# A change to a kernel

A Trainium2 kernel in Tile. Each change is traced through the code before it is run; then its result is given, and at the end why.

## The inputs

From the reference program:

~~~python
D_MODEL = 1024
BATCH = 1
SEQ = 256
DEPTH = 2
RET_HEADS = 4
RET_DK = 256
RET_DV = 512
RET_CHUNK = 128
MLA_HEADS = 8
MLA_NOPE = 128
MLA_ROPE = 64
MLA_V = 128
MLA_Q_RANK = 256
MLA_KV_RANK = 256
ATTN_Q_BLOCK = 128
MOBA_HEADS = 16
MOBA_DH = D_MODEL // MOBA_HEADS
MOBA_BLOCK = 256
MOBA_TOPK = 3
MOBA_Q_CHUNK = 32
ROPE_THETA = 10000.0
LN_EPS = 1e-5
RMS_EPS = 1e-6
NEG = -1e30
DN_ALPHA = (2.0 * DEPTH) ** 0.25
DN_BETA = (8.0 * DEPTH) ** -0.25
N_EVEN = (DEPTH + 1) // 2
N_ODD = DEPTH // 2
RET_W = RET_HEADS * RET_DV
MLA_W = MLA_HEADS * MLA_V
MOBA_W = MOBA_HEADS * MOBA_DH
EVEN_SPLITS = (RET_HEADS * RET_DK, RET_HEADS * RET_DK, RET_W, RET_W,
               MLA_Q_RANK, MLA_KV_RANK, MLA_ROPE, MLA_W)
EVEN_IN = sum(EVEN_SPLITS)
ODD_SPLITS = (MOBA_W, MOBA_W, MOBA_W, MOBA_W)
ODD_IN = sum(ODD_SPLITS)
kernel_name = "hybrid_retention_mla_moba_deepnorm"
_drawn_inputs = setup_inputs
def setup_inputs(seed: int = 0) -> dict:
    key = jax.random.key(seed)
    ks = jax.random.split(key, 16)
    f32 = jnp.float32
    nrm = lambda k, shape, fan_in, gain=1.0: jax.random.normal(k, shape, f32) * (gain * fan_in ** -0.5)
    x = jax.random.normal(ks[0], (BATCH, SEQ, D_MODEL), f32)
    offs = jax.random.randint(ks[1], (BATCH, 1), 0, 1024, dtype=jnp.int32)
    positions = (offs + jnp.arange(SEQ, dtype=jnp.int32)[None, :]).astype(jnp.int32)
    return {
        "x": x,
        "positions": positions,
        "w_in_even": nrm(ks[2], (N_EVEN, D_MODEL, EVEN_IN), D_MODEL),
        "q_norm_even": 1.0 + 0.02 * jax.random.normal(ks[3], (N_EVEN, MLA_Q_RANK), f32),
        "w_uq_even": nrm(ks[4], (N_EVEN, MLA_Q_RANK, MLA_HEADS * (MLA_NOPE + MLA_ROPE)), MLA_Q_RANK),
        "kv_norm_even": 1.0 + 0.02 * jax.random.normal(ks[5], (N_EVEN, MLA_KV_RANK), f32),
        "w_ukv_even": nrm(ks[6], (N_EVEN, MLA_KV_RANK, MLA_HEADS * (MLA_NOPE + MLA_V)), MLA_KV_RANK),
        "w_out_even": nrm(ks[7], (N_EVEN, RET_W + MLA_W, D_MODEL), RET_W + MLA_W, DN_BETA),
        "w_in_odd": nrm(ks[8], (N_ODD, D_MODEL, ODD_IN), D_MODEL),
        "w_out_odd": nrm(ks[9], (N_ODD, MOBA_W, D_MODEL), MOBA_W, DN_BETA),
        "ln_g": 1.0 + 0.02 * jax.random.normal(ks[10], (DEPTH, D_MODEL), f32),
        "ln_b": 0.02 * jax.random.normal(ks[11], (DEPTH, D_MODEL), f32),
    }
def setup_inputs(seed=0):
    import zlib
    import numpy as np
    out = dict(_drawn_inputs(seed))
    spreads = {}
    factors = {'q_norm_even': 8.0, 'w_uq_even': 2.955, 'kv_norm_even': 8.0}
    for name, (base, spread) in spreads.items():
        noise = np.random.default_rng([zlib.crc32(name.encode()), seed]).standard_normal(out[name].shape)
        drawn = base * np.exp(spread * noise) if base else spread * noise
        out[name] = __import__('jax').numpy.asarray(drawn.astype(out[name].dtype))
    for name, factor in factors.items():
        out[name] = (out[name] * factor).astype(out[name].dtype)
    return out
~~~

## The kernel

This version passes the check below. Parts that the changes do not touch are left out, as marked.

~~~python
import math
from contextlib import ExitStack
import numpy as np
import concourse.bass as bass
import concourse.tile as tile
from concourse import mybir
from concourse._compat import with_exitstack
F32 = mybir.dt.float32
F32R = mybir.dt.float32r
BF16 = mybir.dt.bfloat16
I32 = mybir.dt.int32
AF = mybir.ActivationFunctionType
OP = mybir.AluOpType
AX = mybir.AxisListType
P = 128
S = 256
NT = S // P
DM = 1024
KD = DM // P
RH, RDK, RDV = 4, 256, 512
MH, MN, MR, MV = 8, 128, 64, 128
CH, CD = 16, 64
LN_EPS = 1e-5
RMS_EPS = 1e-6
ALPHA = 4.0 ** 0.25
THETA = 10000.0
MAGIC = 12582912.0
# ... lines 28 to 33 stand in the diff
CPT = 3, 3, 4, 5
MRG = 1, 2, 2, 6
CSC = 3, 3, 3, 3
CAV = 4, 4, 4, 1
MSC = 2, 2, 2, 2
MPT = 5, 4, 3, 3
MAV = 3, 1, 3, 3
# ... lines 41 to 49 stand in the diff
    return list(range(a, a + n))
def _plan():
    units = {}
    def chunk(name, mat, ks, cols):
        units.setdefault(name, []).append((mat, ks, cols))
    def block(name, mat, cols, ks=_r(0, KD)):
        n = DM // len(cols)
        for i in range(0, len(ks), n):
            chunk(name, mat, ks[i:i + n], cols)
    mcols = _r(O_MQ, 256) + _r(O_MKR, 32), _r(O_MKV, 256) + _r(O_MKR + 32, 32)
    for k in range(KD):
        for cols in mcols if k == 0 else (mcols[0] + mcols[1],):
            chunk("m", "in0", [k], cols)
    order = []
    for r in range(RH):
        order += _r(4 * r, 4) + _r(16 + 2 * r, 2) if r % 2 == 0 else _r(16 + 2 * r, 2) + _r(4 * r, 4)
    for h in range(RH):
# ... lines 67 to 73 stand in the diff
            for j in range(2):
                for ks in (_r(0, 4), _r(4, 4)):
                    for o in (O_RV, O_RG):
                        chunk("w", "in0", ks, _r(o + h * RDV + 256 * j, 256))
        block("mg", "in0", _r(O_MG + 256 * h, 256))
        w = MN + MR
        a, b = 2 * h * w, (2 * h + 1) * w
        chunk("uq", "uq", [0, 1], _r(a, MN) + _r(b, MN))
        w = MN + MV
        a, b = 2 * h * w, (2 * h + 1) * w
        chunk("ukv", "ukv", [0, 1], _r(a, MN) + _r(b, MN) + _r(a + MN, MV) + _r(b + MN, MV))
    chunk("uqr", "uq", [0, 1], sum((_r(h * (MN + MR) + MN, MR) for h in range(MH)), []))
    for j in range(2):
        block("oa", "out0", _r(512 * j, 512), order[:12])
    block("ob", "out0", _r(0, DM), order[12:])
    for i in range(2):
# ... lines 90 to 96 left out
    return units, order
CHUNKS, OUT_ORDER = _plan()
WORDS = P * (KD * S + sum(len(ks) * len(cols) for u in CHUNKS.values() for _, ks, cols in u))
CST = {}
DEC = []
def _consts():
    parts, n = [], 0
    def add(name, a):
# ... lines 105 to 107 left out
        parts.append(np.asarray(a, np.float32))
    i = np.arange(P)
    add("ident", np.eye(P))
    add("mask", np.concatenate([np.zeros((P, P)), np.where(i[None, :] <= i[:, None], 0.0, -1e30)], 1))
    inv_r = np.float32(1.0) / np.power(np.float32(THETA), np.linspace(0.0, 1.0, RDK // 2, dtype=np.float32))
    add("inv_r", inv_r.astype(np.float32)[:, None])
    d = np.arange(0, MR, 2, dtype=np.float32) / np.float32(MR)
    inv = np.float32(1.0) / np.power(np.float32(THETA), d)
    add("inv", np.broadcast_to(inv.astype(np.float32)[None, :], (P, MR // 2)))
    q = np.arange(S)
    for h in range(RH):
        rel = (q[None, :] - i[:, None]).astype(np.float64)
        lg = math.log(1.0 - 2.0 ** (-5.0 - h))
        DEC.append(np.where(rel >= 0, np.exp(lg * np.maximum(rel, 0.0)), 0.0) * RDK ** -0.5)
    for name, width in (("gq", 2), ("gkv", 2), ("posn", NT), ("pos", S)):
        CST[name] = (n, n + width)
        n += width
    return np.ascontiguousarray(np.concatenate(parts, 1)), n
CONSTS, NCST = _consts()
DECAY = np.ascontiguousarray(np.stack(DEC, 1), np.float32)
@with_exitstack
def trunk(ctx, tc, stream, x, xt, lng, lnb, w, cst, dec, out):
    nc = tc.nc
    cp = ctx.enter_context(tc.tile_pool(name="const", bufs=1))
    wp = ctx.enter_context(tc.tile_pool(name="weights", bufs=1))
    even = ctx.enter_context(ExitStack())
# ... lines 134 to 151 stand in the diff
        tag = tag or name
        hi = pool.tile(shape, F32R, name=name + "_h", tag=tag + "_h", bufs=bufs)
# ... lines 154 to 169 stand in the diff
            stream.append((mat, ks, cols, extra))
            state["off"] += n * P
        nc.sync.dma_start(raw, bass.AP(tensor=w.tensor, offset=w.offset + at_off[key], ap=[[n, P], [1, n]]))
        return raw, n, ks, cols
    def load(name, tags=None, raw=None):
        raw, n, ks, cols = raw or fetch(name)
# ... lines 176 to 182 stand in the diff
    todo = []
    wino_steps = []
    def add(task, wait=1):
        todo.append([state["tick"] + wait, task])
    def tick():
        slot()
        state["due"] = state.get("due", 0) + RATE
        while state["due"] >= 10:
            state["due"] -= 10
            if wino_steps:
# ... lines 193 to 199 stand in the diff
        for entry in list(todo):
            if entry[0] > state["tick"]:
                continue
            try:
                with tc.issue_after(state["mm"].ins):
                    wait = next(entry[1])
            except StopIteration:
                todo.remove(entry)
                continue
            entry[0] = state["tick"] + (wait or 1)
            if wait:
                return
    def until(ready):
        while not ready():
            tick()
    halfpi = cp.tile([P, 1], F32, name="halfpi")
# ... lines 216 to 220 left out
    idle = wk.tile([P, 512], BF16, name="idle", tag="sd")
    nc.vector.memset(idle, 0.0)
    pidle = at("pidle")
    for _ in range(WARM):
        nc.tensor.matmul(pidle, idle[:, :P], idle, start=True, stop=True)
    xT_hi = cp.tile([P, KD, S], F32R, name="xT_hi")
    xT_lo = cp.tile([P, KD, S], F32R, name="xT_lo")
    def x_rows(k):
        return xT_hi[:, k, :], xT_lo[:, k, :]
    cs = cp.tile([P, NCST], F32, name="cs")
    def cc(name):
        a, b = CST[name]
        return cs[:, a:b]
    ident = cc("ident")
    mask = cc("mask")
    gqn, gkvn = cc("gq"), cc("gkv")
# ... lines 237 to 243 stand in the diff
        if i != 1:
            at_act = split_to(xT_hi[:, k, :], xT_lo[:, k, :], raw[:, :S])
            if k == 2:
                with tc.issue_after(at_act.ins):
                    nc.scalar.dma_start(cs, cst)
        wv = wsplit(raw[:, n - len(cols):], len(cols), None)
        for i2 in range(len(cols) // 288):
            j = max(i2, int(i == 1))
            for t in range(NT):
                mm3(pm[t][j][:, :288], x_rows(k), wv, lambda z: z[:, t * P:(t + 1) * P],
                    lambda z: z[:, i2 * 288:(i2 + 1) * 288], start=k == 0, stop=k == KD - 1)
    H2 = MR // 2
    cosr = wk.tile([P, S], F32, name="cosr")
    sinr = wk.tile([P, 2, S], F32, name="sinr")
    cosn = cp.tile([P, NT, H2], F32, name="cosn")
# ... lines 259 to 261 left out
    ang = wk.tile([P, 2 * S], F32, name="ang", tag="rot_a")[:, :na]
    rounds = wk.tile([P, 2 * S], F32, name="rounds", tag="rot_b")[:, :na]
    nc.vector.tensor_copy(posn, posn_i)
    for t in range(NT):
        nc.vector.tensor_scalar(ang[:, S + t * H2:S + (t + 1) * H2], cc("inv"), posn[:, t:t + 1], None, op0=OP.mult)
    nc.vector.tensor_copy(ang[:, :S], pos_i)
    nc.vector.tensor_scalar(ang[:, :S], ang[:, :S], cc("inv_r"), None, op0=OP.mult)
    nc.vector.tensor_scalar(rounds, ang, 1.0 / (2 * math.pi), MAGIC, op0=OP.mult, op1=OP.add)
    nc.vector.tensor_scalar(rounds, rounds, -MAGIC, None, op0=OP.add)
    rest = 2 * math.pi
    parts = []
    for bits in (2.0 ** -2, 2.0 ** -5, 2.0 ** -15, 2.0 ** -22):
        c = math.floor(rest / bits) * bits
        parts.append(c)
        rest -= c
    parts.append(rest)
    for c in parts:
        nc.vector.scalar_tensor_tensor(ang, rounds, -c, ang, op0=OP.mult, op1=OP.add)
    nc.vector.tensor_scalar(ang, ang, -PI_HI, PI_HI, op0=OP.max, op1=OP.min)
    nc.vector.scalar_tensor_tensor(rounds, ang, -1.0, ang, op0=OP.mult, op1=OP.max)
    angn, absn = [z[:, S:].rearrange("p (t d) -> p t d", t=NT) for z in (ang, rounds)]
    for cos, sin, z, za in ((cosn, [sinn[:, :, i, :] for i in range(2)], angn, absn),
                            (cosr, [sinr[:, i, :] for i in range(2)], ang[:, :S], rounds[:, :S])):
        for i, d in enumerate(sin):
            nc.scalar.activation(d, z, AF.Sin, scale=(1.0, -1.0)[i])
        nc.scalar.activation(cos, za, AF.Sin, bias=halfpi, scale=-1.0)
    def rope(src, t, nt, nh, dst, tag=None):
        b = wk.tile([P, nt * nh * MR], F32, name="rope_b", tag=tag or f"rope_b{nt * nh}")
        def v(z, d):
            return z.rearrange("p (t n d) -> p t n d", t=nt, d=d)
        c4 = cosn[:, t:t + nt, None, :].to_broadcast([P, nt, 2 * nh, H2])
        nc.vector.tensor_tensor(v(dst, H2), v(src, H2), c4, op=OP.mult)
# ... lines 294 to 300 stand in the diff
            pv = pt.rearrange("p (k s) -> p k s", k=2)
            for t in range(NT):
                for k in range(2):
                    nc.tensor.transpose(pv[:, k, t * P:(t + 1) * P], srcs[t][:, (d + k) * P:(d + k + 1) * P], ident)
            split_to(hi[:, d:d + 2, :], lo[:, d:d + 2, :], pv)
    lat = []
    got_qpe = []
    attended = []
    def latents():
        for j, g in ((0, gqn), (1, gkvn)):
            r = wk.tile([P, NT], F32, name=f"rms{j}")
            for t in range(NT):
                junk = wk.tile([P, 256], F32, name="junk", tag="og")
                nc.scalar.activation(junk, pm[t][j][:, :256], AF.Square, accum_out=r[:, t:t + 1])
            nc.vector.tensor_scalar(r, r, 1.0 / 256, RMS_EPS, op0=OP.mult, op1=OP.add)
            rs = wk.tile([P, NT], F32, name=f"rrms{j}")
            nc.gpsimd.tensor_tensor(rs, r, mhalf, op=OP.pow)
            nt = wk.tile([P, NT, 256], F32, name="latn", tag="rT_h", bufs=2)
            latn = [nt[:, t, :] for t in range(NT)]
            for t in range(NT):
                nc.scalar.activation(latn[t], pm[t][j][:, :256], AF.Copy, scale=rs[:, t:t + 1])
            lat.append((latn, g))
        mks = []
        for t in range(NT):
            mk = wk.tile([P, MR], F32, name="mk", tag="mk", bufs=2)
            for j in range(2):
                nc.vector.tensor_copy(mk[:, j * H2:(j + 1) * H2], pm[t][j][:, 256:288])
            mks.append(mk)
        yield LAT1
        both = [wk.tile([P, 4, S], F32R, name="lat_" + e, tag="lat_" + e) for e in "hl"]
        for j in range(2):
            latn, g = lat[j]
            pt = at("pt")
# ... lines 334 to 337 left out
            hi, lo = [z[:, 2 * j:2 * j + 2, :] for z in both]
            for k in range(2):
                nc.scalar.activation(hi[:, k, :], pv[:, k, :], AF.Copy, scale=g[:, k:k + 1])
                nc.vector.scalar_tensor_tensor(lo[:, k, :], pv[:, k, :], g[:, k:k + 1],
                                               hi[:, k, :].bitcast(F32), op0=OP.mult, op1=OP.subtract)
            lat[j] = (hi, lo)
        kds = []
        for t in range(NT):
            kd = wk.tile([P, 2, MR], F32, name="kd", tag="kd", bufs=2)
            rope(mks[t], t, 1, 1, kd[:, 0, :])
            nc.vector.tensor_copy(kd[:, 1, :], kd[:, 0, :])
            kds.append(kd)
        yield LAT2
        pk = at("pk")
        for t in range(NT):
            nc.tensor.transpose(pk[:, t * P:(t + 1) * P], kds[t].rearrange("p a d -> p (a d)"), ident)
        lat.append(split(pk[:, :S], [P, S], "kpe"))
        yield 1
    def block_proj(name, lhs, tiles, nk=KD, ready=None):
        done = 0
        while done < nk:
            ks, wv = load(name)
            for i, k in enumerate(ks):
                if ready:
                    until(lambda: ready(done))
                for t in range(NT):
                    mm3(tiles[t], lhs(k), wv, lambda z: z[:, t * P:(t + 1) * P], lambda z: z[:, i, :],
                        start=done == 0, stop=done == nk - 1)
                done += 1
            tick()
    def blockT_proj(name, o):
        ov = o.rearrange("p (c s) -> p c s", c=2)
        for _ in range(2):
            ks, wv = load(name)
            for i, k in enumerate(ks):
                for c in range(2):
                    mm3(ov[:, c, :], wv, x_rows(k), lambda z: z[:, i, c * P:(c + 1) * P], lambda z: z,
                        start=k == 0 and c == 0, stop=k == KD - 1)
            tick()
# ... lines 377 to 383 stand in the diff
        nc.vector.bn_aggr(mv, stats)
        r = wk.tile([P, 2], F32, name="rstd", tag="rstd", bufs=4)
        sc = 4.0 if half else 1.0
        nc.vector.tensor_scalar(r[:, 1:2], mv[:, 1:2], eps, sc, op0=OP.add, op1=OP.mult)
        nc.gpsimd.tensor_tensor(r[:, 0:1], r[:, 1:2], mhalf[:, :1], op=OP.pow)
        nc.vector.scalar_tensor_tensor(r[:, 1:2], mv[:, 0:1], -1.0, r[:, 0:1], op0=OP.mult, op1=OP.mult)
        return r
# ... lines 391 to 397 stand in the diff
            ks, wv = load("qk")
            for i, k in enumerate(ks):
                for c in range(4):
                    mm3(v4[c // 2][:, c % 2, :], wv, x_rows(k), lambda z: z[:, i, c * P:(c + 1) * P],
                        lambda z: z, start=k == 0 and c % 2 == 0, stop=k == KD - 1)
            tick()
        qkT = []
        until(lambda: "scored" in prev)
        both = [wk.tile([P, 4, S], F32R, name="rqk_" + e, tag="rqk_" + e) for e in "hl"]
        for n, p in enumerate(v4):
            a = wk.tile([P, 2, S], F32, name="rot_a", tag="rot_a")
            b = wk.tile([P, 2, S], F32, name="rot_b", tag="rot_b")
            nc.vector.tensor_tensor(a, p, cosr[:, None, :].to_broadcast([P, 2, S]), op=OP.mult)
            nc.vector.tensor_tensor(b, p, sinr, op=OP.mult)
            nc.vector.tensor_tensor(a, a, b[:, ::-1, :], op=OP.add)
            qkT.append([z[:, 2 * n:2 * n + 2, :] for z in both])
            split_to(*qkT[n], a)
        qT, kT = qkT
        def scores():
            while "o" not in prev:
                yield 0
            got["scored"] = True
            pst = at("pst")
            for c in range(2):
                mm3(pst[:, :S], kT, qT, lambda z: z[:, c, :P], lambda z: z[:, c, :], start=c == 0, stop=c == 1)
            for c in range(2):
                mm3(pst[:, S:S + P], kT, qT, lambda z: z[:, c, P:], lambda z: z[:, c, P:], stop=c == 1)
            sd = wk.tile([P, S + P], F32, name="sd", tag="sd")
            nc.vector.tensor_tensor(sd[:, :S], pst[:, :S], decay, op=OP.mult)
            nc.vector.tensor_tensor(sd[:, S:], pst[:, S:S + P], decay[:, :P], op=OP.mult)
            got["sT"] = split(sd, [P, S + P], "sT")
            yield 1
        add(scores(), SCO[h])
    def values(h, got, prev):
        while "v" not in got or "sT" not in got or "merged" not in prev:
            yield 0
        sT, v = got["sT"], got["v"]
        po = [at("po") for t in range(NT)]
# ... lines 436 to 439 left out
        for t in range(NT):
            st = wk.tile([P, 6], F32, name="st", tag="st", bufs=2)
            nc.vector.bn_stats(st, po[t])
            r = rstd_of(st, LN_EPS, True)
            o = wk.tile([P, RDV], F32, name="ro", tag="ro", bufs=2)
            nc.scalar.activation(o, po[t], AF.Identity, scale=r[:, 0:1], bias=r[:, 1:2])
            got["o"].append(o)
        yield 1
    def merge(h, got):
        while "o" not in got or h > 1 and "room" not in state:
            yield 0
        for t in range(NT):
            nc.vector.tensor_tensor(got["o"][t], got["o"][t], got["g"][t], op=OP.mult)
        yield MRG[h]
        hi = wk.tile([P, 4, S], F32R, name=f"rT{h}_h", tag="rT_h", bufs=2)
        lo = wk.tile([P, 4, S], F32R, name=f"rT{h}_l", tag="rT_l", bufs=2)
        transposed(got["o"], 4, hi, lo)
        for i in range(4):
            catT[4 * h + i] = (hi[:, i, :], lo[:, i, :])
        got["merged"] = True
        yield 1
    def values_gate(h, got, prev):
        pvv = [pp("pv") for t in range(NT)]
        block_proj("v", x_rows, pvv)
        vh = wk.tile([P, NT, RDV], F32R, name="rv_h", tag="rv_h")
        vl = wk.tile([P, NT, RDV], F32R, name="rv_l", tag="rv_l")
        for t in range(NT):
            split_to(vh[:, t, :], vl[:, t, :], pvv[t])
        got["v"] = [(vh[:, t, :], vl[:, t, :]) for t in range(NT)]
        add(values(h, got, prev), VAL[h])
        pg = [pp("pg") for t in range(NT)]
# ... lines 471 to 496 stand in the diff
            yield 0
        vh = wk.tile([P, NT, RDV], F32R, name="rv_h", tag="rv_h")
        vl = wk.tile([P, NT, RDV], F32R, name="rv_l", tag="rv_l")
        while "merged" not in prev:
            yield 0
        g = [wk.tile([P, RDV], F32, name="rgate", tag="rgate", bufs=2) for t in range(NT)]
        def product(o, xs, b, first, last):
            hi, lo = [z.rearrange("p (k c) -> p k c", c=256) for z in wsplit(b, DM, None)]
            for k in range(4):
# ... lines 506 to 522 stand in the diff
            yield 1
            get(2)
            product(of, xa[0][1], raws[2], False, True)
            get(1)
            get(3)
            plus(raws[0], raws[1])
            vt = wk.tile([P, 256], F32, name="vt", tag="vt")
            c11 = wk.tile([P, 256], F32, name="c11", tag="c11")
            nc.scalar.activation(c11, of, AF.Copy)
            nc.vector.tensor_tensor(vt, oa, c11, op=OP.add)
            split_to(vh[:, 0, sl], vl[:, 0, sl], vt)
            plus(raws[1], raws[3])
            plus(raws[3], raws[0])
            yield 1
            product(oa, mz, raws[3], False, False)
            u2 = wk.tile([P, 256], F32, name="u2", tag="u2")
            nc.scalar.activation(u2, oa, AF.Copy)
            plus(raws[2], raws[3])
            yield 1
            product(oe, s1, raws[0], True, False)
            ec = wk.tile([P, 256], F32, name="ec", tag="c11")
# ... lines 544 to 550 stand in the diff
            if j:
                got["v"] = [(vh[:, t, :], vl[:, t, :]) for t in range(NT)]
                add(values(h, got, prev), VAL[h])
            yield 1
# ... lines 555 to 566 stand in the diff
    def softmax(sc, scale, tag, pb):
        nh = len(sc)
        prob = wk.tile([P, nh, 3 * P], F32, name="prob", tag="prob", bufs=pb)
        nm = wk.tile([P, 2, nh], F32, name=tag + "_m", tag=tag + "_m", bufs=3)
        sm = wk.tile([P, 2, nh], F32, name=tag + "_s", tag=tag + "_s", bufs=3)
        parts = ((0, P), (P, P + S))
        for j in range(nh):
            for i, (a, b) in enumerate(parts):
                neg = wk.tile([P, S], F32, name="neg", tag="neg", bufs=2)
                nc.vector.tensor_tensor_reduce(out=neg[:, :b - a], in0=sc[j][:, a:b], in1=mask[:, S - b + a:],
                                               scale=-scale, scalar=3e38, op0=OP.add, op1=OP.min,
                                               accum_out=nm[:, i, j:j + 1])
                nc.scalar.activation(prob[:, j, a:b], neg[:, :b - a], AF.Exp, bias=nm[:, i, j:j + 1], scale=-1.0,
                                     accum_out=sm[:, i, j:j + 1])
        rinv = wk.tile([P, 2, nh], F32, name=tag + "_i", tag=tag + "_i", bufs=3)
        nc.vector.tensor_scalar(sm, sm, 2.0, None, op0=OP.mult)
        nc.vector.reciprocal(rinv, sm)
        for j in range(nh):
            for i, (a, b) in enumerate(parts):
                nc.scalar.activation(prob[:, j, a:b], prob[:, j, a:b], AF.Copy, scale=rinv[:, i, j:j + 1])
# ... lines 587 to 597 left out
    def prob_T(prob, j, tag, bufs):
        pt = at("ppt")
        for b in range(3):
            nc.tensor.transpose(pt[:, b * P:(b + 1) * P], prob[:, j, b * P:(b + 1) * P], ident)
        return split(pt[:, :3 * P], [P, 3 * P], tag, bufs=bufs)
# ... lines 603 to 605 left out
    def rotary_queries():
        _, wv = load("uqr")
        pr = [pp("pr") for t in range(NT)]
# ... lines 609 to 613 left out
        for t in range(NT):
            z = wk.tile([P, MH * MR], F32, name="qr", tag="ro", bufs=2)
            rope(pr[t], t, 1, MH, z, "rot_b")
            qr.append(z)
        hi, lo = [wk.tile([P, MH // 2, S], F32R, name="qpe_" + e) for e in "hl"]
        lat.append((hi, lo))
        def later():
            while 3 not in catT:
                yield 0
            transposed(qr, MH // 2, hi, lo)
            got_qpe.append(1)
            yield 1
        add(later(), QR)
        tick()
    def mla(p):
        until(lambda: p == 0 or p - 1 in attended)
        qlat, kvlat, kpe, qpe = lat
        pg = pp("pmg")
        blockT_proj("mg", pg)
        sg = gate(pg, [P, 512], "mgate", 1)
        both = [wk.tile([P, 4, S], F32R, name="mqk_" + e, tag="mqk_" + e) for e in "hl"]
        def nope(wv, l, n):
            pn = pp("pn")
# ... lines 637 to 641 left out
            hi, lo = [z[:, 2 * n:2 * n + 2, :] for z in both]
            split_to(hi, lo, pv)
            return hi, lo
        _, uq = load("uq")
        qn = nope(uq, qlat, 0)
        tick()
        _, ukv = load("ukv")
        kn = nope(ukv, kvlat, 1)
        pvv = pp("pvv")
# ... lines 651 to 654 left out
        v = split(pvv.rearrange("p (t c) -> p t c", t=NT), [P, NT, 256], "mv")
        tick()
        def attend():
            while not got_qpe:
                yield 0
            sc = [at("sc") for a in range(2)]
# ... lines 661 to 664 left out
            yield MPT[p]
            pTs = [prob_T(prob, a, "pT", 2) for a in range(2)]
            yield MAV[p]
            po = at("pom")
# ... lines 669 to 672 left out
            nc.vector.tensor_tensor(og, pov, sg.rearrange("p (a s) -> p a s", a=2), op=OP.mult)
            hi, lo = split(og, [P, 2, S], f"mT{p}", tag="mT", bufs=2)
            for i in range(2):
                catT[16 + 2 * p + i] = (hi[:, i, :], lo[:, i, :])
            attended.append(p)
            yield 1
        add(attend(), MSC[p])
    def out_proj(name, ks, src, last, between, pieces, spare=(), nxt=""):
        acc = [[(a, b, (pp if a % 512 == 0 else at)("acc")) for a, b in pieces[t]] for t in range(NT)]
        def part(n, wv, t, cols=None):
            for a, b, o in [cols] if cols else acc[t]:
                mm3(o[:, :b - a], src[ks[n]], wv, lambda z: z[:, t * P:(t + 1) * P],
                    lambda z: z[:, 0, a:b], start=n == 0, stop=n == len(ks) - 1)
        n0 = len(ks) - last
        early = [load(name)[1] for _ in range(3)]
        for t in range(NT):
            for n in range(3):
                until(lambda: ks[n] in src)
                part(n, early[n], t)
                tick()
        for n in range(3, n0):
            _, wv = load(name)
            until(lambda: ks[n] in src)
            for t in range(NT):
                part(n, wv, t)
            tick()
        held = [load(name, spare[i] if i < len(spare) else None)[1] for i in range(last)]
        ahead = [(n, load(n)) for n in nxt]
        for cols in acc[0]:
            for n in range(last):
                until(lambda: ks[n0 + n] in src)
                part(n0 + n, held[n], 0, cols)
                tick()
        assert not todo
        turns = between(0, acc[0])
        for cols in acc[1]:
            for n in range(last):
                if turns and cols is acc[1][-1] and n >= last - 2:
# ... lines 711 to 713 left out
    def layer_norm(y, acc, alpha, g, b, square, after):
        n = len(acc)
        parts = [slice(a, e) for a, e, _ in acc]
        r = wk.tile([P, 2], F32, name="lr", tag="lr", bufs=2)
        mv = wk.tile([P, 2], F32, name="lmv", tag="lmv", bufs=2)
        def total(j, sl, **kw):
            if "normed" in state:
                with tc.issue_after(state.pop("normed").ins):
                    return total(j, sl, **kw)
            nc.vector.scalar_tensor_tensor(y[:, sl], y[:, sl], alpha, acc[j][2][:, :sl.stop - sl.start],
                                           op0=OP.mult, op1=OP.add, **kw)
        if square:
            sm = wk.tile([P, n + 1], F32, name="lsm", tag="lst", bufs=2)
            for j, sl in enumerate(parts):
                total(j, sl, accum_out=sm[:, j:j + 1])
            nc.vector.tensor_tensor(sm[:, 0:1], sm[:, 0:1], sm[:, 1:2], op=OP.add)
            nc.vector.tensor_scalar(mv[:, 0:1], sm[:, 0:1], 1.0 / DM, None, op0=OP.mult)
            nc.vector.tensor_scalar(mv[:, 1:2], sm[:, 0:1], -1.0 / DM, None, op0=OP.mult)
            sq = wk.tile([P, DM], F32, name="lsq", tag="lsq")
            nc.scalar.activation(sq, y, AF.Square, bias=mv[:, 1:2], accum_out=sm[:, n:n + 1])
            nc.vector.tensor_scalar(r[:, 1:2], sm[:, n:n + 1], 1.0 / DM, LN_EPS, op0=OP.mult, op1=OP.add)
        else:
            st = wk.tile([P, n, 6], F32, name="lst", tag="lst", bufs=2)
            for j, sl in enumerate(parts):
                total(j, sl)
                nc.vector.bn_stats(st[:, j, :], y[:, sl])
            nc.vector.bn_aggr(mv, st)
            nc.vector.tensor_scalar(r[:, 1:2], mv[:, 1:2], LN_EPS, None, op0=OP.add)
        nc.gpsimd.tensor_tensor(r[:, 0:1], r[:, 1:2], mhalf[:, :1], op=OP.pow)
        for sl in parts[:2]:
            nc.vector.scalar_tensor_tensor(y[:, sl], y[:, sl], mv[:, 0:1], g[:, sl], op0=OP.subtract, op1=OP.mult)
        for j, sl in enumerate(parts):
            if j > 1:
                nc.vector.scalar_tensor_tensor(y[:, sl], y[:, sl], mv[:, 0:1], g[:, sl], op0=OP.subtract, op1=OP.mult)
            state["normed"] = nc.vector.scalar_tensor_tensor(y[:, sl], y[:, sl], r[:, 0:1], b[:, sl],
                                                             op0=OP.mult, op1=OP.add)
            if after:
                after(j, sl)
    def affine_rows(layer, tags):
        pair = []
        for src, tag in zip((lng, lnb), tags):
            tl = wk.tile([P, DM], F32, name=f"{tag}_ln{layer}", tag=tag)
            nc.scalar.dma_start(tl, bass.AP(tensor=src.tensor, offset=src.offset + layer * DM, ap=[[0, P], [1, DM]]))
            pair.append(tl)
        return pair
# ... lines 759 to 776 stand in the diff
        block_proj("oa", lambda k: catT[k], pa, 12, lambda i: OUT_ORDER[i] in catT)
        for t in range(NT):
# ... lines 779 to 789 stand in the diff
            d = 4 * j
            pt = at("pt")
            pv = pt.rearrange("p (k s) -> p k s", k=4)
            for i in range(4):
                nc.tensor.transpose(pv[:, i, :], xn[t][:, (d + i) * P:(d + i + 1) * P], ident)
            sl = (slice(None), slice(d, d + 4), slice(t * P, (t + 1) * P))
            state["turned"] = split_to(xT_hi[sl], xT_lo[sl], pv)
        layer_norm(xn[t], acc, 1.0, *rows, False, None)
        return [lambda: turn(0), lambda: turn(1)]
    held, turns = out_proj("ob", OUT_ORDER[12:], catT, TAIL, after_even, [((0, 512), (512, 1024))] * 2,
             [[n + e for e in ("_h", "_l")] for n in ("rqk", "mqk", "lat", "qpe")], ["cv"] * HOLD)
    even.close()
    wk = ctx.enter_context(tc.tile_pool(name="odd", bufs=1))
    rows = affine_rows(1, ("lng", "lnb"))
    oT = {}
# ... lines 805 to 809 left out
    def tables():
        pt = at("pt")
# ... lines 812 to 815 left out
        nc.scalar.activation(cost, pt[:, :S], AF.Copy)
        for i in range(2):
            nc.scalar.activation(sint[:, i, :], pt[:, S:], AF.Copy, scale=(1.0, -1.0)[i])
# ... lines 819 to 827 left out
    def attend_odd(q, qT, kT, v, got):
        st = {}
        def first():
            sc = [at("sc") for a in range(4)]
# ... lines 832 to 837 left out
        def third():
            for d in range(2):
                po = at("poc")
# ... lines 841 to 844 left out
                og = wk.tile([P, S], F32, name="cog", tag="og", bufs=2)
                for a in range(2):
                    rs = slice(a * CD, (a + 1) * CD)
                    nc.vector.tensor_tensor(og[rs, :], pov[:CD, a, :], got["g"][rs, d * S:(d + 1) * S], op=OP.mult)
                oT[2 * q + d] = split(og, [P, S], f"oT{2 * q + d}")
        first()
        yield CPT[q]
        second()
        yield CAV[q]
        while "g" not in got:
            yield 0
        third()
        yield 1
    vs = []
    for i in range(2):
        vs.append([pp("pvo") for t in range(NT)])
# ... lines 861 to 864 left out
    for t in range(NT):
        for n, (_, (ks, wv)) in enumerate(held):
# ... lines 867 to 872 left out
    for n in range(len(held), 8):
        if "turned" in state:
            with tc.issue_after(state.pop("turned").ins):
# ... lines 876 to 880 left out
        tick()
    for i in range(2):
        hi, lo = [wk.tile([P, NT, 512], F32R, name=f"cv{i}_{e}") for e in "hl"]
        for t in range(NT):
            split_to(hi[:, t, :], lo[:, t, :], vs[i][t])
        values.append((hi, lo))
    def rotated(n):
        pj = pp("pj")
        blockT_proj("c" + n, pj)
        pv = pj.rearrange("p (c s) -> p c s", c=2)
        a = wk.tile([P, 2, S], F32, name="rot_a", tag="rot_a")
        b = wk.tile([P, 2, S], F32, name="rot_b", tag="rot_b")
        nc.vector.tensor_tensor(a, pv, cost[:, None, :].to_broadcast([P, 2, S]), op=OP.mult)
        nc.vector.tensor_tensor(b, pv, sint, op=OP.mult)
        nc.vector.tensor_tensor(a, a, b[:, ::-1, :], op=OP.add)
        return split(a, [P, 2, S], f"c{n}", bufs=2)
    for q in range(4):
        got = {}
        qT, kT = rotated("q"), rotated("k")
        add(attend_odd(q, qT, kT, values[q // 2], got), CSC[q])
        pg = pp("pg")
        blockT_proj("cg", pg)
        got["g"] = gate(pg, [P, 512], "cgate", 2)
    def after_odd(t, acc):
        def store(j, cols):
            (nc.sync, nc.scalar, nc.sync)[j].dma_start(out[t * P:(t + 1) * P, cols], xn[t][:, cols])
        if t == 0:
            state.pop("normed")
        layer_norm(xn[t], acc, ALPHA, *rows, t == 0, store)
    out_proj("o1", _r(0, 8), oT, TAIL, after_odd,
             (((0, 512), (512, 1024)), ((0, 512), (512, 768), (768, 1024))))
    assert state["off"] == WORDS and not any(left.values())
def _pack(mats, xt, stream):
    out = []
    for m, ks, cols, extra in stream:
        a = mats[m].reshape(-1, P, mats[m].shape[1])
        a = a[ks][:, :, cols].transpose(1, 0, 2).reshape(P, -1)
        if extra:
            a = np.concatenate([xt[ks[0]], a], 1)
        out.append(a.reshape(-1))
    return np.concatenate(out)
def kernel(x, positions, w_in_even, q_norm_even, w_uq_even, kv_norm_even, w_ukv_even,
# ... lines 923 to 925 left out
    A = np.asarray
    mats = {"in0": A(w_in_even)[0], "uq": A(w_uq_even)[0], "ukv": A(w_ukv_even)[0], "out0": A(w_out_even)[0],
            "in1": A(w_in_odd)[0], "out1": A(w_out_odd)[0]}
    xs = A(x)[0]
    pos = np.ascontiguousarray(A(positions)[0], np.int32).view(np.float32)
    arrays = {
        "x": np.ascontiguousarray(xs),
        "lng": np.ascontiguousarray(A(ln_g)),
        "lnb": np.ascontiguousarray(A(ln_b)),
        "xt": np.ascontiguousarray(xs.T.reshape(KD, P, S).transpose(1, 0, 2)),
        "cst": np.concatenate([CONSTS, A(q_norm_even)[0].reshape(2, P).T, A(kv_norm_even)[0].reshape(2, P).T,
                               pos.reshape(NT, P).T, np.broadcast_to(pos, (P, S))], 1),
        "dec": DECAY,
# ... lines 939 to 948 left out
    arrays["w"] = _pack(mats, xs.T.reshape(KD, P, S), stream)
    r = run_bass_kernel_spmd(nc, [arrays], core_ids=[0])
    return r.results[0]["out"].reshape(1, S, DM)
~~~

## The check

Each version is built for the chip and then run in the instruction-level simulator with its race detector on. The run must end, and the outputs must be finite and agree with the reference within bounds. A version can fail by a data race, a semaphore race, a deadlock, NaN or inf, wrong values, a read of memory that it has not written, or a refusal by the build. The simulator fills memory that was never written with NaN and refuses most reads of bytes that still belong to an earlier tile. Tile gives a tile its slot at its first write; tiles of one tag take their slots in the order in which the code first writes them, while other ready work may be reordered; a deadlock over slots is found when the kernel is built.

## Change 1, to the kernel above

~~~diff
--- before.py
+++ after.py
@@ -28,6 +28,8 @@
 PI_HI = 3.1415925
 WBUFS = 5
 RAWN = 3
+WRAWN = 4
+WFIRST = 2
 TAIL = 5
 HOLD = 5
 SCO = 6, 4, 5, 8
@@ -41,9 +43,7 @@
 VAL = 1, 2, 1, 1
 LAT1, LAT2, QR = 5, 1, 7
 WARM = 9
-RATE = 11
-RAWS = tuple(f"r{i}" for i in range(RAWN + 4))
-WRAWS = RAWS[RAWN:]
+RATE, LOOK, ADDLOOK = 12, 5, 6
 OFF = np.cumsum([0, 1024, 1024, 2048, 2048, 256, 256, 64, 1024])
 O_RQ, O_RK, O_RV, O_RG, O_MQ, O_MKV, O_MKR, O_MG = [int(v) for v in OFF[:8]]
 def _r(a, n):
@@ -67,7 +67,7 @@
         ev = [h * RDK + 2 * i for i in range(RDK // 2)]
         od = [c + 1 for c in ev]
         block("qk", "in0", [O_RQ + c for c in ev + od] + [O_RK + c for c in ev + od])
-        if h == 0:
+        if h < WFIRST:
             block("v", "in0", _r(O_RV + h * RDV, RDV))
             block("g", "in0", _r(O_RG + h * RDV, RDV))
         else:
@@ -134,18 +134,25 @@
     wk = even.enter_context(tc.tile_pool(name="even", bufs=1))
     ps = ctx.enter_context(tc.tile_pool(name="psum", bufs=1, space=bass.MemoryType.PSUM))
     def pp(name):
-        tags = state["pp"]
-        state["ppn"] += 1
-        return ps.tile([P, 512], F32, name=name, tag=tags[state["ppn"] % len(tags)])
+        return ps.tile([P, 512], F32, name=name, tag="pp", bufs=4)
     def at(name):
         return ps.tile([P, 512], F32, name=name, tag="at", bufs=4)
     def mm3(o, a, b, ca, cb, start=False, stop=False):
         nc.tensor.matmul(o, ca(a[0]), cb(b[0]), start=start, stop=False, skip_group_check=True)
         nc.tensor.matmul(o, ca(a[1]), cb(b[0]), start=False, stop=False, skip_group_check=True)
         state["mm"] = nc.tensor.matmul(o, ca(a[0]), cb(b[1]), start=False, stop=stop, skip_group_check=True)
+    def noted(ins):
+        state["hist"].append((state["chunk"], ins))
+        return ins
+    def behind():
+        state["chunk"] += 1
+        old = [i for c, i in state["hist"] if c <= state["chunk"] - LOOK]
+        return tc.issue_after(old[-1].ins) if old and "go" in state else ExitStack()
     def split_to(hi, lo, src):
-        done = nc.scalar.activation(hi, src, AF.Copy)
-        nc.vector.tensor_tensor(lo, src, hi.bitcast(F32), op=OP.subtract)
+        done = state["act"] = nc.scalar.activation(hi, src, AF.Copy)
+        state["dve"] = nc.vector.tensor_tensor(lo, src, hi.bitcast(F32), op=OP.subtract)
+        if not state.get("weights"):
+            noted(state["dve"])
         return done
     def split(src, shape, name, pool=None, tag=None, bufs=1):
         pool = pool or wk
@@ -154,16 +161,14 @@
         lo = pool.tile(shape, F32R, name=name + "_l", tag=tag + "_l", bufs=bufs)
         split_to(hi, lo, src)
         return hi, lo
-    state = {"off": 0, "tick": 0, "pp": ("p0", "p1", "p2", "p3"), "ppn": -1, "raw": RAWS, "rawn": -1}
+    state = {"off": 0, "tick": 0, "hist": [], "chunk": 0}
     left = {n: list(u) for n, u in CHUNKS.items()}
     at_off = {}
     def fetch(name, extra=0, home=None, unit=None):
         mat, ks, cols = unit or left[name].pop(0)
         n = len(ks) * len(cols) + extra
-        if not home:
-            state["rawn"] += 1
-            home = state["raw"][state["rawn"] % len(state["raw"])]
-        raw = wk.tile([P, n], F32, name="raw", tag=home)
+        home, bufs = home if type(home) is tuple else (home, 1) if home else ("raw", RAWN)
+        raw = wk.tile([P, n], F32, name="raw", tag=home, bufs=bufs)
         key = mat, tuple(ks), tuple(cols)
         if key not in at_off:
             at_off[key] = state["off"]
@@ -176,7 +181,11 @@
         return ks, [t.rearrange("p (k c) -> p k c", c=len(cols)) for t in wsplit(raw, n, tags)]
     def wsplit(raw, n, tags):
         if not tags:
-            return split(raw, [P, n], "w", wp, "w", WBUFS)
+            with behind():
+                state["weights"] = True
+                pair = split(raw, [P, n], "w", wp, "w", WBUFS)
+                state["weights"] = False
+            return pair
         hi, lo = [wk.tile([P, n], F32R, name="w_" + t, tag=t) for t in tags]
         split_to(hi, lo, raw)
         return hi, lo
@@ -193,7 +202,7 @@
                 done = next(wino_steps[0], None)
                 if done is None:
                     wino_steps.pop(0)
-                elif done:
+                elif done and "go" in state:
                     slot()
     def slot():
         state["tick"] += 1
@@ -237,7 +246,7 @@
     posn_i, pos_i = cc("posn").bitcast(I32), cc("pos").bitcast(I32)
     pm = [[(pp, at)[j](f"pm{t}{j}") for j in range(2)] for t in range(NT)]
     xn = [cp.tile([P, DM], F32, name=f"xn{t}") for t in range(NT)]
-    homes = [None] * 4 + [n + e for n in ("rqk", "mqk", "rv") for e in ("_h", "_l")]
+    homes = [None] * 3 + [("wraw", WRAWN)] + [n + e for n in ("rqk", "mqk", "rv") for e in ("_h", "_l")]
     first = [fetch("m", 0 if i == 1 else S, homes[i]) for i in range(KD + 1)]
     for i, (raw, n, ks, cols) in enumerate(first):
         k = ks[0]
@@ -294,7 +303,7 @@
         s4 = sinn[:, t:t + nt, :, :].rearrange("p t a d -> p t (a d)")[:, :, None, :].to_broadcast([P, nt, nh, MR])
         nc.vector.tensor_tensor(v(b, MR), v(src, MR), s4, op=OP.mult)
         bv, dv = [z.rearrange("p (n a d) -> p n a d", a=2, d=H2) for z in (b, dst)]
-        nc.vector.tensor_tensor(dv, dv, bv[:, :, ::-1, :], op=OP.add)
+        noted(nc.vector.tensor_tensor(dv, dv, bv[:, :, ::-1, :], op=OP.add))
     def transposed(srcs, n, hi, lo):
         for d in range(0, n, 2):
             pt = at("pt")
@@ -377,7 +386,7 @@
     def gate(src, shape, name, bufs):
         s = wk.tile(shape, F32, name=name, tag=name, bufs=bufs)
         nc.scalar.activation(s, src, AF.Tanh, scale=0.5)
-        nc.vector.scalar_tensor_tensor(s, s, 1.0, src, op0=OP.add, op1=OP.mult)
+        noted(nc.vector.scalar_tensor_tensor(s, s, 1.0, src, op0=OP.add, op1=OP.mult))
         return s
     def rstd_of(stats, eps, half):
         mv = wk.tile([P, 2], F32, name="mv", tag="mv", bufs=4)
@@ -391,7 +400,8 @@
     catT = {}
     def retention(h, got, prev):
         decay = wk.tile([P, S], F32, name="decay", tag="decay")
-        nc.scalar.dma_start(decay, dec[:, h, :])
+        with tc.issue_after(state["act"].ins):
+            nc.scalar.dma_start(decay, dec[:, h, :])
         pq, pkk = pp("pq"), pp("pkk")
         v4 = [z.rearrange("p (c s) -> p c s", c=2) for z in (pq, pkk)]
         for _ in range(KD // 2):
@@ -471,26 +481,33 @@
         block_proj("g", x_rows, pg)
         got["g"] = [gate(pg[t], [P, RDV], "rgate", 2) for t in range(NT)]
         add(merge(h, got))
+    sums = []
     def x_sums():
         halves = []
         for j in range(2):
-            r = wk.tile([P, 4, S], F32, name="xraw", tag="mqk_" + "hl"[j])
-            nc.sync.dma_start(r, xt[:, 4 * j:4 * j + 4, :])
+            r = wk.tile([P, 4, S], F32, name="xraw", tag="xs" + "01"[j] + "_h")
+            with tc.issue_after(state["act"].ins):
+                nc.scalar.dma_start(r, xt[:, 4 * j:4 * j + 4, :])
             halves.append(r)
+        yield 1
+        yield 1
         a = [[halves[j][:, :, t * P:(t + 1) * P] for j in range(2)] for t in range(NT)]
         tmp = [wk.tile([P, 2, 4, P], F32, name="xsum", tag="rT_l", bufs=2) for _ in range(2)]
         s1, s3, mz, ms4 = [tmp[i // 2][:, i % 2] for i in range(4)]
-        nc.vector.tensor_tensor(s1, a[1][0], a[1][1], op=OP.subtract)
-        nc.vector.tensor_tensor(s3, a[0][0], a[1][0], op=OP.subtract)
-        nc.vector.tensor_tensor(mz, s1, a[0][0], op=OP.subtract)
-        nc.vector.tensor_tensor(ms4, mz, a[0][1], op=OP.add)
-        out = []
+        for o, x, y, op in ((s1, a[1][0], a[1][1], OP.subtract), (s3, a[0][0], a[1][0], OP.subtract),
+                            (mz, s1, a[0][0], OP.subtract), (ms4, mz, a[0][1], OP.add)):
+            with tc.issue_after(state["dve"].ins):
+                nc.vector.tensor_tensor(o, x, y, op=op)
+            yield 1
         for i, z in enumerate(tmp):
             hi, lo = [wk.tile([P, 2, 4, P], F32R, name=f"xs{i}_{e}", tag=f"xs{i}_{e}") for e in "hl"]
-            split_to(hi, lo, z)
-            out += [(hi[:, n], lo[:, n]) for n in range(2)]
-        return out
+            with tc.issue_after(state["dve"].ins):
+                split_to(hi, lo, z)
+            sums.extend((hi[:, n], lo[:, n]) for n in range(2))
+            yield 1
     def wino(h, got, prev):
+        while "go" not in state:
+            yield 0
         s1, s3, mz, ms4 = sums
         xa = [[[z[:, 4 * j:4 * j + 4, t * P:(t + 1) * P] for z in (xT_hi, xT_lo)] for j in range(2)] for t in range(NT)]
         while "o" not in prev:
@@ -506,17 +523,18 @@
                 mm3(o, xs, (hi, lo), lambda z: z[:, k, :], lambda z: z[:, k, :],
                     start=first and k == 0, stop=last and k == 3)
         def plus(dst, src):
-            nc.vector.tensor_tensor(dst, dst, src, op=OP.add)
+            old = [i for c, i in state["hist"] if c <= state["chunk"] - ADDLOOK]
+            with tc.issue_after(old[-1].ins):
+                nc.vector.tensor_tensor(dst, dst, src, op=OP.add)
         for j in range(2):
             sl = slice(256 * j, 256 * j + 256)
             units = left["w"][:4]
             del left["w"][:4]
             raws = [None] * 5
             def get(i):
-                state["wrn"] = state.get("wrn", -1) + 1
-                raws[i] = fetch("w", home=WRAWS[state["wrn"] % len(WRAWS)], unit=units[min(i, 3)])[0]
-            pa = ps.tile([P, 512], F32, name="pwa", tag="p2")
-            pe = ps.tile([P, 512], F32, name="pwe", tag="p3")
+                raws[i] = fetch("w", home=("wraw", WRAWN), unit=units[min(i, 3)])[0]
+            pa = pp("pwa")
+            pe = at("pwe")
             oa, of, oe = pa[:, :256], pa[:, 256:], pe[:, :256]
             get(0)
             product(oa, xa[0][0], raws[0], True, False)
@@ -544,7 +562,7 @@
             nc.scalar.activation(ec, oe, AF.Copy)
             yield 1
             product(oa, s3, raws[1], False, False)
-            nc.vector.tensor_tensor(g[1][:, sl], ec, oa, op=OP.subtract)
+            noted(nc.vector.tensor_tensor(g[1][:, sl], ec, oa, op=OP.subtract))
             yield 1
             product(oa, xa[1][1], raws[2], False, True)
             split_to(vh[:, 1, sl], vl[:, 1, sl], oa)
@@ -555,12 +573,12 @@
             get(4)
             product(oe, ms4, raws[4], False, True)
             nc.vector.tensor_tensor(g[0][:, sl], oe, u2, op=OP.subtract)
+            for t in range(NT):
+                z = wk.tile([P, 256], F32, name="gt", tag="vt")
+                nc.scalar.activation(z, g[t][:, sl], AF.Tanh, scale=0.5)
+                nc.vector.scalar_tensor_tensor(g[t][:, sl], z, 1.0, g[t][:, sl], op0=OP.add, op1=OP.mult)
             if not j:
                 yield 1
-        for t in range(NT):
-            z = wk.tile([P, RDV], F32, name="gt", tag="rot_a")
-            nc.scalar.activation(z, g[t], AF.Tanh, scale=0.5)
-            nc.vector.scalar_tensor_tensor(g[t], z, 1.0, g[t], op0=OP.add, op1=OP.mult)
         got["g"] = g
         add(merge(h, got))
         yield 1
@@ -759,18 +777,26 @@
     add(latents())
     heads = [{} for _ in range(RH)]
     none = dict.fromkeys(("o", "merged", "scored"), True)
-    retention(0, heads[0], none)
-    sums = x_sums()
-    values_gate(0, heads[0], none)
+    def head(h):
+        prev = heads[h - 1] if h else none
+        retention(h, heads[h], prev)
+        if h < WFIRST:
+            values_gate(h, heads[h], prev)
+    head(0)
     rotary_queries()
     mla(0)
-    state["pp"], state["raw"] = ("p0", "p1"), RAWS[:RAWN]
-    wino_steps += [wino(h, heads[h], heads[h - 1]) for h in range(1, RH)]
-    retention(1, heads[1], heads[0])
+    wino_steps.append(x_sums())
+    head(1)
     mla(1)
-    retention(2, heads[2], heads[1])
+    if WFIRST == 3:
+        head(2)
+    state["go"] = True
+    wino_steps += [wino(h, heads[h], heads[h - 1]) for h in range(WFIRST, RH)]
+    if WFIRST == 2:
+        head(2)
     for t in range(NT):
-        nc.scalar.dma_start(xn[t], x[t * P:(t + 1) * P, :])
+        with tc.issue_after(state["act"].ins):
+            nc.scalar.dma_start(xn[t], x[t * P:(t + 1) * P, :])
     for j in range(2):
         sl = slice(j * 512, (j + 1) * 512)
         pa = [pp("pa") for t in range(NT)]
@@ -779,11 +805,11 @@
             nc.vector.scalar_tensor_tensor(xn[t][:, sl], xn[t][:, sl], ALPHA, pa[t], op0=OP.mult, op1=OP.add)
     state["room"] = True
     mla(2)
-    retention(3, heads[3], heads[2])
+    head(3)
     mla(3)
     while wino_steps:
         tick()
-    state["pp"], state["raw"] = ("p0", "p1", "p2", "p3"), RAWS
+    del state["go"]
     rows = affine_rows(0, ("rv_l", "rv_h"))
     def after_even(t, acc):
         def turn(j):
~~~

### Trace

1. The diff in order.
- Constants: adds WRAWN = 4, WFIRST = 2, LOOK = 5 and ADDLOOK = 6. RATE goes from 11 to 12, and RAWS/WRAWS go.
- `_plan`: heads 0 and 1 get "v"/"g" blocks; heads 2 and 3 keep "w" units.
- `pp`: one tag "pp" with 4 bufs replaces p0..p3.
- `noted`, `behind` and `split_to`: bookkeeping plus ordering edges.
- `fetch`: tag "raw" with 3 bufs, tag "wraw" with 4.
- `wsplit`: wraps the "w" split in `behind()`.
- `tick`: the extra `slot()` only under "go".
- `homes`: three "raw", one "wraw", then six named tags.
- `rope`, `gate` and `retention`: notes and an issue edge.
- `x_sums`: becomes a generator. Its raw tiles move from mqk_h/mqk_l to xs0_h/xs1_h; `tmp` stays on "rT_l", bufs=2.
- `wino`: waits for "go", takes `pp("pwa")` and `at("pwe")`, and applies the gate per half on tag "vt".
- Driver: `x_sums()` is queued after `mla(0)`; heads 0 and 1 run `values_gate`.

2. PSUM banks. "pp" 4 + "at" 4 = 8 banks of 2 KiB, the whole of PSUM as the Trainium skill's PSUM page gives it. At the start `pm` takes 2 pp and 2 at, and `pidle` one at. `retention(0)` adds pq and pkk, making 4 pp. `latents` reads pm at tick 1. During `wino`, pwa plus pq and pkk is 3, and pwa plus the two "oa" accumulators is 3. For at, pwe plus the two `po` or two `sc` is 3. No overflow here.

3. Space. The seven raw slots of 1024 fp32 (4 KiB) become 3 + 4 slots of the same largest tile. `vt` is already 256 fp32. The xraw tile is 4 x 256 = 1024 fp32, as large as the xs tile of 2 x 4 x 128. No growth of note.

4. `homes`. There are KD + 1 = 9 fetches, and 3 + 1 + 6 = 10 entries, enough. The first three fill "raw" with bufs 3 and the fourth goes to "wraw". Head 0's later raws reuse slots once the first splits have read them. Closed.

5. Stream. Units popped: heads 0 and 1 take four "v" and four "g" chunks each, while heads 2 and 3 take `left["w"][:4]` twice, 8 units each. `_plan` emits 2 x 2 x 2 = 8 per head. `not any(left.values())` holds for these units.

6. xraw on xs0_h/xs1_h (bufs 1). Question: does the later `hi` of the same tag wait on itself? s1, s3, mz and ms4 are all the readers of `halves`, and all come before the first `split_to`. That tag alone is fine.

7. `tmp` on "rT_l". The lines are
`tmp = [wk.tile([P, 2, 4, P], F32, name="xsum", tag="rT_l", bufs=2) for _ in range(2)]`
and in `merge`
`lo = wk.tile([P, 4, S], F32R, name=f"rT{h}_l", tag="rT_l", bufs=2)`.
Two slots serve both. Before, `x_sums()` ran at once after `retention(0)`, so both tmp tiles were written and read before any `merge`. Now it is queued after `mla(0)`. Question: has `merge(0)` written rT0_l by then?

8. Ticks by hand. "go" is absent and `wino_steps` is empty, so one slot per tick.
- `retention(0)`: four "qk" chunks, ticks 1-4. `scores` is added at 4 with SCO[0] = 6, due 10. `latents` works at 1, 6 and 7.
- "v": four chunks, ticks 5-8. `values(0)` is added, due 9, and yields 0 until sT exists.
- "g": four chunks, ticks 9-12. `scores` runs at 10 and `values` at 11, giving "o". `merge(0)` is added at 12, due 13.
- `rotary_queries`: tick 13. `merge(0)` multiplies and yields MRG[0] = 1, due 14.
- `mla(0)`: two "mg" ticks, one after "uq", one after "ukv", ticks 14-17. At tick 14 `merge(0)` runs `transposed(got["o"], 4, hi, lo)` and writes rT0_l.
- `wino_steps.append(x_sums())` comes after tick 17.
So rT0_l is the first "rT_l" tile by three ticks.

9. Life of rT0_l. `catT[4 * h + i] = (hi[:, i, :], lo[:, i, :])` keeps it. Its readers are the matmuls of `block_proj("oa", lambda k: catT[k], pa, 12, ...)`, since `mm3` reads `a[1]`. Both passes of `for j in range(2)` read catT[0..3], and both come after `head(1)`, `mla(1)` and `head(2)`.

10. `x_sums` steps in `head(1)`. Two empty yields pass, then s1 writes tmp[0], which takes the second and last slot. s3 also goes to tmp[0]. Then mz = s1 - a[0][0] writes tmp[1] = `tmp[2 // 2]`, which needs a third slot. Can tmp[0] be freed first? No: mz itself reads s1 in tmp[0], and so does the later split of `z = tmp[0]`. The only other release is rT0_l.

11. Can the scheduler reach the "oa" readers of rT0_l without tmp[1]? One tag is first written in code order, so rT1_l comes behind tmp[1]. `until(lambda: ready(done))` makes the code write `merge(1)` before "oa" reaches catT[4..7]; that lo then has no slot. The j = 0 accumulators end on k = 4..7, so their last two weight chunks and both pp banks stay held. The j = 1 pass needs two more pp banks. `wino(2)` starts on "go" and head 1's "merged", and its long-lived `pwa` competes for them. Its products with s1, mz, s3 and ms4 need the xs tiles, which are split only after the blocked `mz`, and they keep slots of the five-slot "w" ring.

12. The new edges tighten this. `split_to` notes rT1_l's and tmp's subtractions, and under "go" `behind()` puts each weight split's subtraction after the last noted instruction at least LOOK = 5 chunks old. The subtractions of weight splits for later chunks can therefore be ordered behind the blocked subtraction itself. Those edges, the bank count and the "w" ring leave no visible way to complete both j passes' reads of rT0_l.

13. Could rT0_l's slot come free otherwise? No other code overwrites or drops `catT[0..3]`, and `merge` has `h > 1 and "room" not in state` exactly because two rT slots are occupied until "oa" is done. Two live merge tiles fill the tag, so two long-lived sums cannot fit after the first merge.

14. Remaining places. `plus` uses `old[-1]`, which needs history six chunks back; by then heads 0 and 1 have noted many. The gate on half columns writes `g[t][:, sl]` after both of that half's subtractions. `del state["go"]` follows its setting. `state["dve"]` and `state["act"]` exist from the first split. The two xraw DMAs and the decay load carry only issue edges in addition to the tile dependencies. Nothing earlier fails there.

15. Weighing. The slot demand on "rT_l" is rT0_l + tmp[0] + tmp[1] = 3 against 2. It follows from the code order at ticks 14 and 18 onward, not from run timing. mz waits for a release that only "oa" can give, while "oa" waits for rT1_l, queued behind mz. The forecast is a slot deadlock found when the kernel is built. The small doubt is whether the scheduler can draw every "oa" read of rT0_l forward.

Verdict before the run: it deadlocks (chance of passing: 6 in 100).

### Result

The version deadlocked.

~~~text
DeadlockException: Deadlock detected!
Tile raw_1882 (needed by I-1883, InstDMACopy from kernel.py::177) is waiting for a slot of tag 'wraw' of pool 'even' (bufs=4); all of that tag's slots are held by raw_1532, raw_1628, raw_1646, raw_1648.
Tile xs0_h_1133 (needed by I-1135, InstActivation from kernel.py::152) is waiting for a slot of tag 'xs0_h' (without tag= or offset=, a tile's tag is its name) of pool 'even' (bufs=1); all of that tag's slots are held by xraw_917.
Tile xsum_1044 (needed by I-1077, InstTensorTensor from kernel.py::500) is waiting for a slot of tag 'rT_l' of pool 'even' (bufs=2); all of that tag's slots are held by rT0_l_774, xsum_1043.
Tile raw_1864 (needed by I-1865, InstDMACopy from kernel.py::177) is waiting for a slot of tag 'raw' (without tag= or offset=, a tile's tag is its name) of pool 'even' (bufs=3); all of that tag's slots are held by raw_1678, raw_1761, raw_1828.
Tile w_h_1791 (needed by I-1793, InstActivation from kernel.py::152) is waiting for a slot of tag 'w_h' (without tag= or offset=, a tile's tag is its name) of pool 'weights' (bufs=5); all of that tag's slots are held by w_h_1630, w_h_1659, w_h_1680, w_h_1724, w_h_1763.
If the tiles on a line above must be live at the same time, raise bufs= for their tag or give some of them another tag.
  line 972, in kernel: with tile.TileContext(nc, schedule_with_timeline_sim=True) as tc:
~~~

## Trying a fix

Step 10 found it: xsum_1044 is tmp[1], first written by mz in I-1077; xsum_1043 is tmp[0], and rT0_l_774 holds the other slot of "rT_l". The sums need another tag: two of the four "wraw" slots stand idle until "go".

~~~diff
--- before.py
+++ after.py
@@ -493,5 +493,5 @@
         yield 1
         a = [[halves[j][:, :, t * P:(t + 1) * P] for j in range(2)] for t in range(NT)]
-        tmp = [wk.tile([P, 2, 4, P], F32, name="xsum", tag="rT_l", bufs=2) for _ in range(2)]
+        tmp = [wk.tile([P, 2, 4, P], F32, name="xsum", tag="wraw", bufs=WRAWN) for _ in range(2)]
         s1, s3, mz, ms4 = [tmp[i // 2][:, i % 2] for i in range(4)]
         for o, x, y, op in ((s1, a[1][0], a[1][1], OP.subtract), (s3, a[0][0], a[1][0], OP.subtract),
~~~

The two sums take "wraw" slots whose only earlier tile is the fourth first fetch, read long before. Each is 1024 fp32, as large as a "w" unit, so space does not grow. In code order their splits come before wino's fetches, since x_sums leads wino_steps; "rT_l" then holds only merge tiles. The remaining risk is a fault hidden so far, in the new weight edges or the shared PSUM tags. Chance of passing: 84 in 100.

The patched version passed the check.

The run confirms the cure: with the sums on "wraw" the build orders every instruction and the outputs agree; the patched version was not run on a chip. No fault in the new weight edges or the shared PSUM tags showed under the check. The queue position of `x_sums()` and the rest of the change stay. In exchange, `wino`'s first fetches share "wraw" with the two sums until those are split. Before "go" three of the four "wraw" slots hold nothing and the fourth only an early fetch, so more than the two named above stand idle.

## Why change 1 failed

A tile waits at its first write until a slot of its tag is free, and tiles of one tag are first written in code order; the stated check gives both rules. Before the change `x_sums()` ran whole between `retention(0)` and `values_gate(0)`, so both sums came ahead of every `merge` tile on that tag and had been read when those needed it.

On a chip. The build stops while the instructions are being ordered, so no program exists and nothing reaches a chip.

The trace in hindsight. The forecast was right. Steps 8 and 10 decided it and hold in this: the first merge tile is in place before the sums, and `mz` needs a third slot. Step 8's margin of three ticks counts only to the append; the first two steps of `x_sums()` write no sum, so `s1` falls on tick 20, six ticks after rT0_l.

The weakest part is step 11, where a shortage of "pp" banks as an obstacle is a guess: the message lists no PSUM tag, though it does list the full "w" ring that the same step names. That the edges of step 12 took part likewise stays unshown: the patched version passes with those edges and bank counts unchanged, so they do not deadlock by themselves. Step 6's "That tag alone is fine" holds, since "xs0_h" waits in the message because the blocked `mz` has yet to read its raw tile.

The result settles the doubt left in step 15: the scheduler did not bring every "oa" read of rT0_l forward.

To carry over. When a change moves code that borrows a shared tag, recount which tiles of that tag are live at the new place. A tile kept for a late reader, as rT0_l is for "oa", takes a slot that was free at the old place.
